# A change to a kernel

A Trainium2 kernel in Tile. Each change is traced through the code before it is run; then its result is given, and at the end why.

## The inputs

From the reference program:

~~~python
D_MODEL = 1024
BATCH = 1
SEQ = 512
DEPTH = 2
GRID_W = 64
CTX_LEN = 256
MIX_WIDTH = D_MODEL
NA_HEADS = 6
NA_HEAD_DIM = 64
NA_WIDTH = NA_HEADS * NA_HEAD_DIM
NA_WIN_H = 8
NA_WIN_W = 16
NA_QBLOCK = 16
NA_STRIP = NA_QBLOCK + NA_WIN_W
DIFF_HEADS = 4
DIFF_QK_DIM = 48
DIFF_V_DIM = 2 * DIFF_QK_DIM
DIFF_WIDTH = DIFF_HEADS * DIFF_V_DIM
DIFF_QBLOCK = 128
ROPE_BASE = 10000.0
CONV_WIDTH = MIX_WIDTH - NA_WIDTH - DIFF_WIDTH
CONV_TAPS = 31
COL_SPLITS = (NA_WIDTH, NA_WIDTH, DIFF_WIDTH, DIFF_WIDTH,
              NA_WIDTH, NA_WIDTH, DIFF_WIDTH, DIFF_WIDTH,
              CONV_WIDTH, CONV_WIDTH, CONV_WIDTH)
IN_COLS = 4 * NA_WIDTH + 4 * DIFF_WIDTH + 3 * CONV_WIDTH
EPS = 1e-6
NEG_INF = -1e30
CHUNK = 64
NORM_EPS = 1e-6
FFN_HALF = 0.5
D_FF = 2816
A_HEAD_DIM = 64
A_WIDTH = D_MODEL // 2
A_HEADS = A_WIDTH // A_HEAD_DIM
W_LORA = 64
A_LORA = 64
G_LORA = 128
GN_EPS = 64e-5
A_PROJ = 3 * A_WIDTH + W_LORA + A_LORA + G_LORA
B_WIDTH = D_MODEL // 2
B_BLOCKS = 8
def setup_inputs(seed=0):
    out = dict(first_inputs(seed))
    for name, value in second_inputs(seed + 1).items():
        if name != "x":
            out[name + "_2"] = value
    return out
def setup_inputs(seed=0):
    import zlib
    import numpy as np
    out = dict(_drawn_inputs(seed))
    spreads = {}
    factors = {'na_rpb': 8.0,
     'diff_lq1': 3.847,
     'diff_lk1': 3.18,
     'conv_b': 3.907,
     'conv_ln_b': 6.978,
     'l0_k_k_2': 34.151,
     'l0_k_a_2': 4.872,
     'l0_lnx_b_2': 5.23,
     'l0_gate_a_b_2': 8.0,
     'l0_gate_x_b_2': 8.0,
     'l0_ffn2_post_g_2': 3.397,
     'l1_ffn1_post_g_2': 3.596,
     'l1_ffn2_pre_g_2': 3.256,
     'l1_ffn2_post_g_2': 4.622,
     'l1_mix_post_g_2': 3.031}
    for name, (base, spread) in spreads.items():
        noise = np.random.default_rng([zlib.crc32(name.encode()), seed]).standard_normal(out[name].shape)
        drawn = base * np.exp(spread * noise) if base else spread * noise
        out[name] = __import__('jax').numpy.asarray(drawn.astype(out[name].dtype))
    for name, factor in factors.items():
        out[name] = (out[name] * factor).astype(out[name].dtype)
    return out
~~~

## The kernel

This version passes the check below. Parts that the changes do not touch are left out, as marked.

~~~python
import math
from collections import deque
from contextlib import ExitStack
from itertools import chain, islice
import numpy as np
import concourse.bass as bass
import concourse.tile as tile
from concourse import mybir
F32 = mybir.dt.float32
F32R = mybir.dt.float32r
BF16 = mybir.dt.bfloat16
I32 = mybir.dt.int32
# ... lines 13 to 15 left out
PSUM = bass.MemoryType.PSUM
D = 1024
T = 512
TC = 256
FF = 2816
NT = 4
KC = 8
NEG = -1e30
NBLK = ((0, 2), (0, 3), (1, 4), (2, 4))
NB0 = (0, 2, 5, 8)
def pack_feat(w):
    K, N = w.shape
    return w.reshape(K // 128, 128, N // 128, 128).transpose(2, 1, 0, 3).reshape(N // 128, 128, K)
def pack_tok(w, kcs):
    K, N = w.shape
# ... lines 31 to 66 left out
def na_bias(rpb):
# ... lines 68 to 71 left out
    for b, (lo, hi) in enumerate(NBLK):
        for kb in range(lo, hi):
            qc = b * 16 + np.arange(16)
            kc = kb * 16 + np.arange(16)
            st = np.clip(qc - 8, 0, 48)
            ok = (kc[None, :] >= st[:, None]) & (kc[None, :] < st[:, None] + 16)
            dc = np.clip(kc[None, :] - qc[:, None] + 15, 0, 30)
# ... lines 79 to 96 left out
        self.parts, self.at, self.n = [], {}, 0
    def add(self, name, a):
        self.at[name] = (self.n, self.n + a.shape[1])
# ... lines 100 to 109 left out
def layout(inp):
    i = {k: np.asarray(v) for k, v in inp.items()}
    f32 = np.float32
    A = {'x': perm_tokens(i['x'][0]), 'ctx': i['ctx'][0]}
# ... lines 114 to 135 left out
    before = (p[None, :] < p[:, None]).astype(f32)
# ... lines 137 to 179 left out
    A = {n: np.ascontiguousarray(a) for n, a in A.items()}
# ... lines 181 to 206 left out
class Kern:
# ... lines 208 to 222 left out
        self.ident = self.k('ident')
# ... lines 224 to 227 left out
        self.plan, self.ready, self.flip = deque(), deque(), 0
# ... lines 229 to 236 left out
    def mm(self):
        return self.mmp.tile([128, 512], F32, name="mm", tag="mm")
    def gm(self):
        return self.mmp.tile([128, 512], F32, name="gm", tag="gm")
    def bank(self):
        self.flip ^= 1
        return self.mm() if self.flip else self.gm()
# ... lines 244 to 275 left out
    def wform(self, name, i, part, extra):
        nc, H = self.nc, 512
# ... lines 278 to 317 left out
    def rsqrt(self, ss, scale, eps, w=1, floor=None, pool=None):
# ... lines 319 to 351 left out
    def pre_g(self, x, t, g, nat=False):
# ... lines 353 to 361 left out
        for hf, p in enumerate(ps):
            k0 = hf * 4
            if nat:
                pv = p.rearrange("p (k r c) -> p k r c", k=4, r=8)
                ho = hh[:, k0:k0 + 4, :].rearrange("p k (r b c) -> p k r b c", r=8, b=4)[:, :, :, t, :]
                lo = hl[:, k0:k0 + 4, :].rearrange("p k (r b c) -> p k r b c", r=8, b=4)[:, :, :, t, :]
            else:
                pv = p.rearrange("p (k c) -> p k c", k=4)
# ... lines 370 to 385 left out
        nc.scalar.activation(xn, x, AF.Copy, scale=r)
# ... lines 387 to 397 left out
    def first_start(self, tiles, m):
        nc = self.nc
        fl = Filler()
        with self.tc.tile_pool(name="fs", bufs=1) as fs, self.tc.tile_pool(name="fw", bufs=8) as self.raws:
# ... lines 402 to 430 left out
            def apply(half):
                for k in range(half * 4, half * 4 + 4):
                    for i, hh, hl, cs in ((0, self.hh, self.hl, slice(0, T)), (1, self.ch, self.cl, slice(T, T + TC))):
                        h, A, B = hT[:, k, cs], m[:, i, 8 + k:9 + k], m[:, i, k:k + 1]
# ... lines 435 to 459 left out
    def gemm_tok_g(self, src, base, nk, streams, done, late0=2):
        nc = self.nc
        ch = out_chunks(nk)
# ... lines 463 to 504 left out
    def post_done(self, xs, g, half, next_pre, part, store=None):
        nc = self.nc
        st, last, old = {}, [iter(())], [iter(())]
# ... lines 508 to 570 left out
        pr = fp.tile([128, 3, 256], F32, name="pr", tag="pr", bufs=2)[:, 0:2].rearrange("p a n -> p (a n)")
# ... lines 572 to 579 left out
    def hidden_fast(self, get, fp, tp, t, ah, al):
# ... lines 581 to 584 left out
        z = fp.tile([128, 3, 256], F32, name="pr", tag="pr", bufs=2)
        p1 = tp.tile([128, 1, 256], F32, name="p1", tag="p1", bufs=2)
# ... lines 587 to 607 left out
        pr = z[:, 1:3].rearrange("p a n -> p (a n)")
# ... lines 609 to 613 left out
        self.gp, self.gu, self.first = tp, [], True
# ... lines 615 to 657 left out
    def mods(self, l, m, groups):
        nc = self.nc
        cv = self.cvec.rearrange("p k s t -> p k (s t)")
        for n in groups:
            g = MOD[n]
            p = self.gm()
            for c in range(4):
                w = self.get(f'w_mod{l}', n * 4 + c)
                for wi in range(2 if w[1] is not None else 1):
                    for k in range(2):
                        cc = cv if w[1] is not None else self.cfull
# ... lines 669 to 675 left out
    def mod_columns(self, l, m, g, rows, p):
# ... lines 677 to 682 left out
        if g in (2, 3):
            b = self.v(f'g_pre{l}')[:, g * 4 - 8:g * 4 - 4].unsqueeze(1).to_broadcast([128, 2, 4])
# ... lines 685 to 687 left out
    def gate_row(self, m, i, l, tag):
# ... lines 689 to 691 left out
        for hf in range(2):
            p = self.mm()
            for k in range(4):
                c = 16 + hf * 4 + k
                nc.tensor.matmul(p[:, k * 128:(k + 1) * 128], m[:, i, c:c + 1].to_broadcast([128, 128]), self.ident, start=True, stop=True)
            nc.vector.tensor_tensor(g[:, hf * 512:(hf + 1) * 512], r[:, hf * 512:(hf + 1) * 512], p, ALU.mult)
        return g
    def first_proj_tok(self, name, upd, evac, mod=None):
# ... lines 700 to 703 left out
        for c in range(4):
            w = self.get(name, c)
            for t, p in enumerate(ps):
                hx = (self.hh, self.hl) if t < 4 else (self.ch, self.cl)
# ... lines 708 to 714 left out
            if mod:
                l, m, n = mod
                w = self.get(f'w_mod{l}', n * 4 + c)
                q = self.mm()
# ... lines 719 to 721 left out
                nc.scalar.copy(self.mrow4[c * 32:c * 32 + 4], q[0:4])
                if c == 3:
                    self.mod_columns(l, m, MOD[n], self.mrow4, self.mm())
            yield
    def first_proj_feat(self, name, i, upd, evac):
# ... lines 727 to 729 left out
        evac(p, slice(0, T))
        yield 24 * 216
        if upd:
            p = self.gm()[:, :TC]
            self.gemm_feat(p, w, self.ch, self.cl)
            evac(p, slice(T, T + TC))
# ... lines 736 to 751 left out
    def first_layer(self, l, qk, xcs, m, mnext):
# ... lines 753 to 758 left out
        with self.tc.tile_pool(name=f"ap{l}", bufs=1) as ap:
# ... lines 760 to 795 left out
            for i in range(2):
                wa, wb = self.get(f'cv_a{l}', i), self.get(f'cv_b{l}', i)
                for n, z, y in zs:
                    hx = (self.hh, self.hl) if n == T else (self.ch, self.cl)
                    pa, pb = self.gm()[:, :n], self.mm()[:, :n]
# ... lines 801 to 803 left out
                    nc.scalar.activation(th, pb, AF.Tanh, scale=0.5)
                    zo = z[:, i, 15:15 + n]
                    if n == T:
                        for b in range(4):
                            bs = slice(b * 128, (b + 1) * 128)
# ... lines 809 to 812 left out
            def conv():
                cw = self.v(f'conv_w{l}')
                for n, z, y in zs:
                    for i in range(2):
# ... lines 817 to 824 left out
                        nc.scalar.activation(o, o, AF.Identity, bias=self.v(f'conv_b{l}', i), scale=0.5)
                    nt = n // 128
                    st = ap.tile([128, 4, 6], F32, name="bst", tag="bst")
                    mv = ap.tile([128, 4, 2], F32, name="bmv", tag="bmv")
                    yn = z.rearrange("p i n -> p (i n)")[:, 0:2 * n].rearrange("p (t f) -> p t f", f=256)
                    pss = [self.mm() for _ in range(nt // 2)]
                    for t in range(nt):
                        p = pss[t // 2][:, (t % 2) * 256:(t % 2) * 256 + 256]
                        for i in range(2):
                            nc.tensor.transpose(p[:, i * 128:(i + 1) * 128], y[:, i, t * 128:(t + 1) * 128], self.ident)
                    for t in range(nt):
                        p = pss[t // 2][:, (t % 2) * 256:(t % 2) * 256 + 256]
                        nc.vector.bn_stats(st[:, t], p)
                        nc.vector.bn_aggr(mv[:, t], st[:, t])
# ... lines 839 to 843 left out
                    for i in range(2):
                        p = self.mm()
                        for t in range(nt):
                            nc.tensor.transpose(p[:, t * 128:(t + 1) * 128], yn[:, t, i * 128:(i + 1) * 128], self.ident)
                        sw = y[:, i]
                        nc.scalar.activation(sw, p[:, :n], AF.Silu, bias=self.v(f'conv_ln_b{l}', i), scale=self.v(f'conv_ln_g{l}', i))
# ... lines 850 to 856 left out
            def silu(g):
                def evac(p, cs):
                    nc.scalar.activation(g[:, cs], p, AF.Tanh, scale=0.5)
# ... lines 860 to 862 left out
            def roped(dst):
                def evac(t, p):
                    o = dst(t).rearrange("p (g n) -> p g n", g=8)[:, :, 0:48]
                    p8 = p.rearrange("p (g n) -> p g n", g=8)
                    if t >= 4:
                        nc.scalar.copy(o, p8)
                        return
                    t2 = eroom()[:, :384].rearrange("p (g n) -> p g n", g=8)
                    C = rope[:, t * 96:t * 96 + 48].unsqueeze(1).to_broadcast([128, 8, 48])
                    nc.vector.tensor_tensor(o, p8, C, ALU.mult)
                    for h in range(2):
                        for b in range(2):
                            c, d = h * 24 + b * 12, h * 24 + 12 - b * 12
                            S = rope[:, t * 96 + 48 + c:t * 96 + 60 + c].unsqueeze(1).to_broadcast([128, 8, 12])
                            nc.vector.tensor_tensor(t2[:, :, c:c + 12], p8[:, :, d:d + 12], S, ALU.mult)
# ... lines 878 to 882 left out
            def kparts(k, p, cs):
                for h in range(2):
                    r, o = slice(h * 64, h * 64 + 64), slice(64 - h * 64, 128 - h * 64)
                    nc.scalar.copy(k[r, h, cs], p[r])
                    nc.vector.tensor_tensor(k[o, h, cs], p[r], k[r, h, cs].bitcast(F32), ALU.subtract)
            def qparts(q, ql, p, cs, scale):
                part = int(cs.start >= T)
                q, ql, cs = q[part], ql[part], slice(cs.start - part * T, cs.stop - part * T)
                for h in range(2):
                    r, o = slice(h * 64, h * 64 + 64), slice(64 - h * 64, 128 - h * 64)
                    nc.scalar.activation(q[r, h, cs], p[r], AF.Copy, scale=scale)
                    nc.scalar.activation(q[o, h, cs], p[r], AF.Copy, scale=scale)
                    nc.vector.scalar_tensor_tensor(ql[r, h, cs], p[r], scale, q[r, h, cs].bitcast(F32), ALU.mult, ALU.subtract)
# ... lines 896 to 903 left out
            def scores(dst, op, h, t, cs):
                k, q, ql = op
                qs = slice(t % 4 * 128, t % 4 * 128 + 128)
                nc.tensor.matmul(dst, q[t // 4][:, h, qs], k[:, h, cs], start=True, stop=False)
                nc.tensor.matmul(dst, ql[t // 4][:, h, qs], k[:, h, cs], start=False, stop=True)
            class Diff:
                scale = 48 ** -0.5
# ... lines 911 to 914 left out
                def prep(s, h):
                    op = Diff.ops[h] = operands()
                    for src, ts, parts in ((lambda t: ktok[:, t], ((0, 4), (4, 6)), lambda p, cs: kparts(op[0], p, cs)),
                                           (lambda t: qtok[t], ((4, 6), (0, 4))[0 if upd else 1:], lambda p, cs: qparts(op[1], op[2], p, cs, 1.0))):
                        for t0, t1 in ts:
                            p = self.mm()
                            for t in range(t0, t1):
                                nc.tensor.transpose(p[:, (t - t0) * 128:(t - t0 + 1) * 128], src(t)[:, h * 128:(h + 1) * 128], self.ident)
                            parts(p[:, :(t1 - t0) * 128], slice(t0 * 128, t1 * 128))
                            yield
                def S(s):
                    s.s = []
                    for m in range(2):
                        z = self.acc().rearrange("p a n -> p (a n)")
                        for c0, c1 in ((0, 512), (512, 768)) if s.t < 4 else ((512, 768),):
                            scores(z[:, c0:c1], Diff.ops[s.h], m, s.t, slice(c0, c1))
                        s.s.append(z)
                def soft(s):
# ... lines 933 to 935 left out
                    for m in range(2):
                        nc.vector.tensor_reduce(mx[:, m:m + 1], s.s[m][:, k0:768], AX.X, ALU.max)
                        nc.vector.tensor_scalar(mx[:, m:m + 1], mx[:, m:m + 1], -s.scale, None, ALU.mult)
                    for m in range(2):
                        nc.scalar.activation(s.e[m][:, k0:768], s.s[m][:, k0:768], AF.Exp, bias=mx[:, m:m + 1], scale=s.scale, accum_out=sm[:, m:m + 1])
# ... lines 941 to 947 left out
                def tr(s):
                    s.w = troom(768).rearrange("p (b n) -> p b n", b=6)
                    for b0, b1 in ((0, 4), (4, 6)) if s.t < 4 else ((4, 6),):
                        p = self.mm()
                        for b in range(b0, b1):
                            nc.tensor.transpose(p[:, (b - b0) * 128:(b - b0 + 1) * 128], s.e[:, b * 128:(b + 1) * 128], self.ident)
                        nc.scalar.copy(s.w[:, b0:b1].rearrange("p b n -> p (b n)"), p[:, :(b1 - b0) * 128])
                def C(s):
                    p = self.mm()
# ... lines 957 to 960 left out
                    nc.scalar.activation(o, p[:, :96], AF.Copy, scale=s.r)
                    j = eroom()
                    nc.scalar.activation(j[:, :96], o, AF.Square, accum_out=dss[:, s.t * 4 + s.h:s.t * 4 + s.h + 1])
            class Local:
# ... lines 965 to 969 left out
                def S(s):
# ... lines 971 to 975 left out
                    for h in range(2):
                        z = self.acc().rearrange("p a n -> p (a n)")
                        if s.nl:
                            scores(z[:, 512 - s.nl:512], Local.ops[s.pr], h, s.t, slice(s.lo * 128, s.hi * 128))
                        scores(z[:, 512:768], Local.ops[s.pr], h, s.t, slice(512, 768))
                        s.s.append(z)
                def soft(s):
# ... lines 983 to 985 left out
                    for h in range(2):
                        z = s.s[h][:, 768 - n:768]
                        if s.nl:
                            nc.vector.tensor_tensor_reduce(out=s.e[h][:, :n], in0=z, in1=s.bias[:, h, 640 - n:640], op0=ALU.add, op1=ALU.max,
                                                           scale=1.0, scalar=NEG, accum_out=mx[:, h:h + 1])
# ... lines 991 to 1002 left out
                def tr(s):
                    s.w = troom(1280).rearrange("p (b h n) -> p b h n", b=5, h=2)
                    nb = s.hi - s.lo + 2
                    for b0 in range(0, nb, 2):
                        b1 = min(b0 + 2, nb)
                        p = self.mm()
                        for b in range(b0, b1):
                            for h in range(2):
                                c = ((b - b0) * 2 + h) * 128
                                nc.tensor.transpose(p[:, c:c + 128], s.e[h][:, b * 128:(b + 1) * 128], self.ident)
                        (nc.scalar.copy if b0 < 4 else nc.vector.tensor_copy)(s.w[:, b0:b1].rearrange("p b h n -> p (b h n)"), p[:, :(b1 - b0) * 256])
                def C(s):
                    p = self.mm()
# ... lines 1016 to 1019 left out
                    for h in range(2):
                        r = slice(h * 64, h * 64 + 64)
# ... lines 1022 to 1038 left out
            def diff_norm():
                r = self.rsqrt(dss, 1.0 / 96, 1e-6, nq * 4)
                for t in range(nq):
# ... lines 1042 to 1044 left out
                    p = self.mm()
                    for i in range(3):
                        nc.tensor.transpose(p[:, i * 128:(i + 1) * 128], qtok[t][:, i * 128:(i + 1) * 128], self.ident)
# ... lines 1048 to 1050 left out
            def collect(g, k, scale):
                for hh, hl, cs in [(self.hh, self.hl, slice(0, T))] + ([(self.ch, self.cl, slice(T, W))] if upd else []):
                    if scale == 1.0:
                        self.split(hh[:, k], hl[:, k], g[:, cs])
                    else:
                        nc.scalar.activation(hh[:, k], g[:, cs], AF.Copy, scale=scale)
                        nc.vector.scalar_tensor_tensor(hl[:, k], g[:, cs], scale, hh[:, k].bitcast(F32), ALU.mult, ALU.subtract)
# ... lines 1058 to 1070 left out
            for n, (nm, up, ev) in enumerate((('df_k', True, roped(lambda t: ktok[:, t])), ('df_q', upd, roped(lambda t: qtok[t])),
                               ('df_v', True, lambda t, p: nc.scalar.copy(vdf[:, t], p)),
                               ('na_v', True, lambda t, p: nc.scalar.copy(vna[:, t], p)))):
                for _ in self.first_proj_tok(f'{nm}{l}', up, ev, (1, mnext, n) if upd else (1, m, n + 2) if n > 1 else None):
# ... lines 1075 to 1086 left out
            def up(f, *args):
                with self.tc.high_priority(offset=0):
                    f(*args)
            for n, u in enumerate(units):
# ... lines 1091 to 1109 left out
                up(u.S)
                up(u.soft)
                if n:
                    up(units[n - 1].norm)
                if isinstance(u, Diff) and u.h < 3:
                    if n % nq == nq - pace['prep']:
                        pre = Diff.prep(None, u.h + 1)
                    up(next, pre, None)
                fl.run(pace['part'])
                if n >= LT:
                    up(units[n - LT].tr)
                fl.run(1 - pace['part'])
                if n >= LT:
                    up(units[n - LT].C)
# ... lines 1124 to 1137 left out
    def stick(self, sp, oh, ol, out):
        nc, a = self.nc, self.a
        zero = sp.tile([128, 1], F32, name="zero")
        nc.vector.memset(zero, 0.0)
        one, nought = nc.gpsimd.to_reg(1.0), nc.gpsimd.to_reg(0.0)
# ... lines 1143 to 1150 left out
        def qkv(pr):
            p = yield from proj('sv', pr)
            vf = sp.tile([128, T], F32, name="vf", tag="vf")
            nc.scalar.copy(vf, p)
            p = yield from proj('sk', pr)
            k = [sp.tile([128, T], F32R, name="k" + z, tag="k" + z, bufs=2) for z in 'hl']
            self.split(k[0], k[1], p)
            p = self.gm()
            for t in range(NT):
                nc.tensor.transpose(p[:, t * 128:(t + 1) * 128], vf[:, t * 128:(t + 1) * 128], self.ident)
            v = [sp.tile([128, T], F32R, name="v" + z, tag="v" + z, bufs=3) for z in 'hl']
# ... lines 1162 to 1164 left out
            q = [sp.tile([128, T], F32R, name="q" + z, tag="q" + z, bufs=2) for z in 'hl']
            self.split(q[0], q[1], p)
            ops[pr] = q, k, v
        class Unit:
            def __init__(s, pr, i):
                s.pr, s.i, s.n = pr, i, 128 * (i + 1)
            def S(s):
                q, k, _ = ops[s.pr]
                n, qs = s.n, slice(s.i * 128, (s.i + 1) * 128)
                z = self.acc()
                for x, y in ((0, 0), (0, 1), (1, 0)):
                    for h in range(2):
                        r = slice(h * 64, h * 64 + 64)
                        nc.tensor.matmul(z[:, h, :n], q[x][r, qs], k[y][r, :n], start=(x + y == 0), stop=(x == 1))
                b = s.b = sp.tile([128, 2, T], F32, name="b", tag="b", bufs=3)
                o = s.o = sp.tile([128, 2, T], F32, name="o", tag="o", bufs=2)
                nc.scalar.activation(o[:, :, :n], z[:, :, :n], AF.Sigmoid, scale=-0.125)
                nc.scalar.activation(b[:, :, :n], z[:, :, :n], AF.Sigmoid, scale=0.125)
                d = slice(n - 128, n)
# ... lines 1184 to 1186 left out
            def soft(s):
                b, o, n = s.b, s.o, s.n
                for h in range(2):
                    ro = o[:, h, :n][:, ::-1]
                    nc.vector.tensor_tensor_scan(ro, ro, zero.to_broadcast([128, n]), 1.0, ALU.mult, ALU.add)
                nc.vector.tensor_tensor(b[:, :, :n - 1], b[:, :, :n - 1], o[:, :, 1:n], ALU.mult)
            def tr(s, w):
                for k0 in range(0, s.i + 1, 2):
                    k1 = min(k0 + 2, s.i + 1)
                    p = self.mm()
                    for kb in range(k0, k1):
                        for h in range(2):
                            c = ((kb - k0) * 2 + h) * 128
                            nc.tensor.transpose(p[:, c:c + 128], s.b[:, h, kb * 128:(kb + 1) * 128], self.ident)
                    pv = p.rearrange("p (k h n) -> p k h n", k=2, h=2)[:, :k1 - k0]
                    self.split(w[0][:, k0:k1, :, s.i % 2], w[1][:, k0:k1, :, s.i % 2], pv)
        prm = lambda u: u.rearrange("p (b r c) -> p r b c", r=8, b=4)
        def C(pr, j, w):
# ... lines 1205 to 1207 left out
            for h in range(2):
                todo = [(kb, x, y) for kb in range(last + 1) for x, y in ((0, 0), (0, 1), (1, 0))]
                todo.append(todo.pop(2))
                for n, (kb, x, y) in enumerate(todo):
                    cs = slice(128 if kb == last else 0, 256)
                    m = w[y][:, kb, h].rearrange("p i n -> p (i n)")[:, cs]
                    nc.tensor.matmul(p[:, h, cs], v[x][:, kb * 128:(kb + 1) * 128], m, start=(n == 0), stop=(n == len(todo) - 1))
            for h in range(2):
                hs = slice(h * 64, h * 64 + 64)
                nat = p[hs, h].rearrange("p (r b c) -> p r b c", r=4, b=4)
                self.split(prm(oh[hs, pr])[:, 4 * j:4 * j + 4], prm(ol[hs, pr])[:, 4 * j:4 * j + 4], nat)
# ... lines 1219 to 1226 left out
        for n in range(len(units) + LAG):
            if n in (28, 32):
                fl.set(islice(out, 6), 6 * 1300, 4)
            if n < len(units):
                units[n].S()
# ... lines 1232 to 1234 left out
            if 0 <= n - 2 < len(units):
                u = units[n - 2]
                if u.i % 2:
                    w = [sp.tile([128, u.i + 1, 2, 2, 128], F32R, name=f"w{u.i}{z}", tag=f"w{u.i}{z}") for z in 'hl']
# ... lines 1239 to 1245 left out
    def even(self, sp, oh, ol, room, out):
# ... lines 1247 to 1257 left out
        ch = lambda u: u.rearrange("p (c n) -> p c n", c=8)
        H = [slice(0, 64), slice(64, 128)]
        omu = sp.tile([128, 14], F32, name="omu")
        nc.vector.tensor_scalar(omu, self.v('mu'), -1.0, 1.0, ALU.mult, ALU.add)
        hv = sp.tile([128, 5, 4], F32, name="hv")
        for j, n in enumerate(('w0', 'a0', 'k_a', 'gate_a_b', 'gate_x_b')):
            nc.vector.tensor_scalar(hv[:, j], self.v(n), 0.5, None, ALU.mult)
        lm = sp.tile([128, 4, 4], F32, name="lm")
# ... lines 1266 to 1271 left out
        sp2 = sp.tile([128, 2, 4], F32, name="sp2")
        nc.vector.tensor_scalar(sp2[:, 0], lm[:, 3], 2.0, None, ALU.mult)
        nc.vector.tensor_scalar(sp2[:, 1], lm[:, 3], -4.0, None, ALU.mult)
        def big(name, bufs=1):
            return sp.tile([128, T], F32, name=name, tag=name, bufs=bufs)
        def tmp(name):
            return sp.tile([128, T], F32, name="w", tag="w", bufs=5)
        def tmp2(name):
            return sp.tile([128, T], F32, name="u", tag="u", bufs=2)
# ... lines 1281 to 1286 left out
            return p
        def shifted(j, name):
            p = yield from proj(j)
            s_ = sp.tile([128, T + 1], F32, name="shl", tag="shl")
            nc.gpsimd.memset(s_[:, 0:1], 0.0)
            nc.scalar.activation(s_[:, 1:], p, AF.Copy, scale=self.v('mu', j))
            o = room[:, 2048 + ne:2560 + ne] if name == "glo" else big(name, 2 if name == 'v' else 1)
            nc.vector.scalar_tensor_tensor(o, p, omu[:, j:j + 1], s_[:, :T], ALU.mult, ALU.add)
            return o
        lora = yield_all(shifted(12, "lora"))
        nc.scalar.activation(lora[0:64], lora[0:64], AF.Tanh)
        glo = yield_all(shifted(13, "glo"))
        nc.scalar.activation(glo, glo, AF.Tanh, scale=0.5)
# ... lines 1300 to 1305 stand in the diff
        def prep(pr, bank):
            s = st[pr]
            r, k, v = s['r'], s['k'], s['v']
            ps = slice(pr * 128, (pr + 1) * 128)
            pw = bank()
            nc.tensor.matmul(pw, wa2[0:64, ps], lora[0:64], start=True, stop=True)
            cs = tmp("cs")
            nc.scalar.activation(cs, pw, AF.Tanh, bias=hv[:, 0, pr:pr + 1], scale=0.5)
            pa = bank()
            nc.tensor.matmul(pa, wa2[64:128, ps], lora[64:128], start=True, stop=True)
            ta = tmp("ta")
            nc.scalar.activation(ta, pa, AF.Tanh, bias=hv[:, 1, pr:pr + 1], scale=0.5)
            sq = tmp("sq")
            nc.scalar.activation(sq, k, AF.Square, scale=self.v('k_k', pr))
            yield 1700
            nc.vector.tensor_scalar(cs, cs, 0.5, 0.5, ALU.mult, ALU.add)
            for g in (slice(0, 256), slice(256, 512)):
                nc.vector.tensor_tensor_scan(cs[:, g], E('run'), cs[:, g], 0.0, ALU.mult, ALU.add)
            Dx = sp.tile([128, 8, 65], F32, name="Dx", tag="Dx")
            nc.gpsimd.memset(Dx[:, :, 0:1], 1.0)
            nc.scalar.activation(Dx[:, :, 1:], ch(cs), AF.Exp, scale=-cdec)
            dc = s['dc'] = sp.tile([128, 8], F32, name="dc", tag="dc", bufs=2)
            nc.gpsimd.tensor_copy(dc, Dx[:, :, 64])
            Di = tmp("Di")
            nc.scalar.activation(Di, cs, AF.Exp, scale=cdec)
            pn = bank()
            for t in range(NT):
                nc.tensor.matmul(pn[:, t * 2:t * 2 + 2], sq[:, t * 128:(t + 1) * 128], E('head'), start=True, stop=True)
            nr = self.rsqrt(pn[:, 0:8], None, None, 8, floor=1e-24, pool=False)
            yield 1700
            pt = bank()
            for t in range(NT):
                nc.tensor.transpose(pt[0:2, t * 128:(t + 1) * 128], nr[:, t * 2:t * 2 + 2], self.ident)
            nT = tmp("nT")[0:2]
            nc.vector.tensor_copy(nT, pt[0:2])
            yield 900
            pk = bank()
            nc.tensor.matmul(pk, E('heads')[0:2, :], nT, start=True, stop=True)
# ... lines 1344 to 1354 stand in the diff
            nc.vector.scalar_tensor_tensor(be, be, 0.5, Di, ALU.mult, ALU.mult)
            kh = ta
            nc.vector.tensor_scalar(kh, ta, -1.0, hv[:, 2, pr:pr + 1], ALU.add, ALU.mult)
            nc.vector.scalar_tensor_tensor(kh, kh, 1.0, k, ALU.add, ALU.mult)
            yield 2000
            kt = sq
            nc.vector.tensor_tensor(kt, kh, Di, ALU.mult)
            nc.vector.scalar_tensor_tensor(kh, r, self.v('r_k', pr), kh, ALU.mult, ALU.mult)
            MTa = s['MTa'] = sp.tile([128, 8, 64], F32, name="MTa", tag="MTa")
# ... lines 1364 to 1378 stand in the diff
                d = tmp("d")[:, 0:256].rearrange("p (c n) -> p c n", c=4)
                nc.gpsimd.tensor_tensor(d, MTa[:, cs], E('diag').unsqueeze(1).to_broadcast([128, 4, 64]), ALU.mult)
# ... lines 1381 to 1391 stand in the diff
            bv = s['bv'] = bvs[pr % 3]
            nc.vector.tensor_tensor(bv, pb, v, ALU.mult)
            yield 900
            s.update(be=be, kt=kt)
# ... lines 1396 to 1415 stand in the diff
            MTa, Z = s['MTa'], s['Z']
            half = lambda n, b=1: [sp.tile([128, 4, 64], F32, name=f"{n}{g}", tag=f"{n}{g}", bufs=b) for g in range(2)]
            X, Y = half("X"), half("Y", 2)
            s['Y'] = Y
            bc = lambda u: u.unsqueeze(1).to_broadcast([128, 4, 64])
            eq = E('eq16')
            R = []
            for g in range(2):
                R.append(self.acc())
                for c in range(2):
                    x = tmp("R")
                    nc.vector.tensor_tensor(x.rearrange("p (n i) -> p n i", i=16), Z[:, g * 4 + c * 2:g * 4 + c * 2 + 2].rearrange("p c t -> p (c t)").unsqueeze(2).to_broadcast([128, 32, 16]),
                                            eq.unsqueeze(1).to_broadcast([128, 32, 16]), ALU.mult)
# ... lines 1429 to 1431 left out
            for i in range(1, 15):
                for g in range(2):
                    z = Z[:, g * 4:g * 4 + 4]
                    n = 15 - i
                    x = sp.tile([128, 4, 14], F32, name="zx", tag="zx", bufs=2)[:, :, :n]
                    nc.vector.tensor_tensor(x, R[g][:, :, i + 1:, i], z[:, :, i:i + 1].to_broadcast([128, 4, n]), ALU.mult)
# ... lines 1438 to 1440 left out
            nc.vector.tensor_tensor(Z, Z, eq.unsqueeze(1).to_broadcast([128, 8, 16]), ALU.add)
            dg = E('diag').rearrange("p (b t) -> p b t", b=4)
            for g in range(2):
                for b in range(4):
                    nc.gpsimd.tensor_tensor(Y[g][:, :, b * 16:b * 16 + 16], Z[:, g * 4:g * 4 + 4], dg[:, b].unsqueeze(1).to_broadcast([128, 4, 16]), ALU.mult)
                nc.vector.transpose(X[g].rearrange("p c n -> p (c n)"), Y[g].rearrange("p c n -> p (c n)"))
            yield
            ch4 = lambda u: u.rearrange("p (c n) -> p c n", c=4)
            def times(out, lt, rhs):
                for c in range(4):
                    for h in H:
                        nc.tensor.matmul(out[h, c], lt(h, c), rhs(h, c), start=True, stop=True)
            for b in (16, 32):
                for g in range(2):
                    q = self.acc()
                    p = ch4(q[:, 1, 0:256])
                    times(p, lambda h, c: MTa[h, g * 4 + c], lambda h, c: X[g][h, c])
                    Tm = sp.tile([128, 4, 64], F32, name="Tm", tag="Tm", bufs=2)
                    nc.vector.tensor_tensor(Tm, p, bc(E(f'lev{b}')), ALU.mult)
                    p = ch4(q[:, 0, 0:256])
                    times(p, lambda h, c: Tm[h, c], lambda h, c: Y[g][h, c])
                    nc.vector.tensor_tensor(Y[g], Y[g], p, ALU.add)
                    if b == 16:
                        nc.vector.transpose(X[g].rearrange("p c n -> p (c n)"), Y[g].rearrange("p c n -> p (c n)"))
# ... lines 1465 to 1506 stand in the diff
                nc.vector.bn_stats(bs[:, c], ya[:, c])
            for c in range(8):
                nc.vector.bn_aggr(mv[:, c], bs[:, c])
            yield 1700
            rs = self.rsqrt(mv[:, :, 1], 1.0, 64e-5, 8, pool=True)
            nc.vector.tensor_tensor(ya, ya, mv[:, :, 0:1].to_broadcast([128, 8, 64]), ALU.subtract)
            nc.vector.tensor_tensor(ya, ya, rs.unsqueeze(2).to_broadcast([128, 8, 64]), ALU.mult)
            yield 1700
        def finish(pr):
            s = st[pr]
            ya, bv = s['y'], s['bv']
# ... lines 1518 to 1526 stand in the diff
            yield 1800
            pg = self.gm()
            nc.tensor.matmul(pg, g2[:, ps], glo, start=True, stop=True)
            nc.vector.tensor_tensor(yf, yf, pg, ALU.mult)
            self.split(prm(oh[:, row]), prm(ol[:, row]), nat(yf))
            yield 1100
        ru = {}
        def lru_x(j):
            p = yield from proj(14 + j)
            xb = sp.tile([128, T + 3], F32, name="xb", tag="xb")
            nc.gpsimd.memset(xb[:, 0:3], 0.0)
            nc.scalar.copy(xb[:, 3:], p)
# ... lines 1539 to 1544 left out
        def lru(j):
            js = slice(j * 128, (j + 1) * 128)
# ... lines 1547 to 1554 left out
            nc.scalar.activation(t2, pa, AF.Tanh, bias=hv[:, 3, j:j + 1], scale=0.5)
            a = sp.tile([128, T], F32, name="la", tag="la")
            nc.scalar.activation(a, t2, AF.Exp, bias=sp2[:, 1, j:j + 1], scale=sp2[:, 1, j:j + 1])
            nc.scalar.activation(t2, t2, AF.Tanh, bias=sp2[:, 0, j:j + 1], scale=sp2[:, 0, j:j + 1])
# ... lines 1559 to 1561 left out
            nc.scalar.activation(ti, px, AF.Tanh, bias=hv[:, 4, j:j + 1], scale=0.5)
            yield 1700
            nc.vector.scalar_tensor_tensor(ti, ti, 1.0, xc, ALU.add, ALU.mult)
            nc.scalar.activation(t2, t2, AF.Sqrt, scale=0.25)
# ... lines 1566 to 1575 left out
        def high(g, by=100):
            while True:
                with self.tc.high_priority(offset=by):
                    if next(g, g) is g:
                        return
                yield
        def steps(*gens):
            gens = list(gens)
            while gens:
                for g in list(gens):
                    if next(g, gens) is gens:
# ... lines 1587 to 1602 left out
        for _ in chain(high(prep(0, self.mm)), steps(high(inverse(0)), tokens(0, self.mm))):
# ... lines 1604 to 1617 left out
def body(nc, tc, a, vat, kat, stages=None):
    names = ['A0', 'A1', 'F01', 'M0', 'F02', 'F11', 'M1', 'F12']
    first, last = (0, 7) if stages is None else (names.index(stages[0]), names.index(stages[1]))
    run = lambda n: first <= names.index(n) <= last
    with ExitStack() as es:
        K = Kern(nc, tc, a, vat, kat, es)
# ... lines 1624 to 1631 left out
        else:
            with ExitStack() as fs:
                fx = K.fx = fs.enter_context(tc.tile_pool(name="fx", bufs=1))
                K.rope = fx.tile([128, 384], F32, name="rope")
                nc.gpsimd.dma_start(K.rope, a['rope'])
                K.ch = fx.tile([128, KC, TC], F32R, name="ch")
# ... lines 1638 to 1650 left out
                for l in range(2):
# ... lines 1652 to 1660 left out
                    with ExitStack() as bs:
# ... lines 1662 to 1666 left out
                        streams = [(K.hh, K.hl, t, t) for t in range(NT)] + ([(K.ch, K.cl, t, 4 + t) for t in range(2)] if upd else [])
                        tiles = xs() + ([xc[:, t, :] for t in range(2)] if upd else [])
                        def next_pre(xx, t):
# ... lines 1670 to 1673 left out
                            return K.pre_mod(xx, t - 4, m2[:, 1, 8:16], m2[:, 1, 0:8], K.ch, K.cl)
# ... lines 1675 to 1699 left out
        def pre(name, nat):
            if name is None:
# ... lines 1702 to 1704 left out
        def ffn(name, nxt, nat):
            nonlocal x
            with ExitStack() as bs:
                K.open_boundary(bs)
                with ExitStack() as f:
                    fp = f.enter_context(tc.tile_pool(name="fp", bufs=1))
                    ts = ExitStack()
                    tp = ts.enter_context(tc.tile_pool(name="tp", bufs=1))
# ... lines 1713 to 1715 left out
                    def back():
                        nonlocal x
                        ts.close()
                        K.xp = f.enter_context(tc.tile_pool(name="xp", bufs=1))
# ... lines 1720 to 1723 left out
        def mixer(name, f, w, nxt, spill):
            nonlocal x
            with ExitStack() as ms:
# ... lines 1727 to 1734 left out
                with tc.tile_pool(name="sp", bufs=1) as sp:
                    if spill:
                        xstore(x)
                        f(sp, oh, ol, xt().rearrange("p t d -> p (t d)"), g)
                    else:
                        f(sp, oh, ol, g)
# ... lines 1741 to 1777 left out
~~~

## The check

Each version is built for the chip and then run in the instruction-level simulator with its race detector on. The run must end, and the outputs must be finite and agree with the reference within bounds. A version can fail by a data race, a semaphore race, a deadlock, NaN or inf, wrong values, a read of memory that it has not written, or a refusal by the build. The simulator fills memory that was never written with NaN and refuses most reads of bytes that still belong to an earlier tile. Tile gives a tile its slot at its first write; tiles of one tag take their slots in the order in which the code first writes them, while other ready work may be reordered; a deadlock over slots is found when the kernel is built. The race detector takes semaphore waits and drains, with what follows from them, as order. Queue order serves between TensorE's matmuls and transposes, except in the row-tile case below; on another engine it does not order a compute instruction's write after an earlier compute instruction's read, whatever the distance. It also counts as data races, when nothing orders them, two engines on one PSUM bank and 32-partition quadrant, reads included; two matmuls from different row tiles of one tiling mode into one bank and quadrant; and two Pool instructions in which different Q7 cores both read or both write the same 16 partitions, the cores being counted from each operand's start partition. A wait on an engine's compute instruction covers its earlier compute instructions. Most reads of SBUF or PSUM bytes last written under another tensor's name are refused, padding included.

## Change 1, to the kernel above

~~~diff
--- before.py
+++ after.py
@@ -1300,6 +1300,9 @@
         nc.vector.tensor_scalar(glo, glo, 0.5, 0.5, ALU.mult, ALU.add)
         cdec = math.exp(-0.5)
         st = {}
+        Sb = [sp.tile([128, 128], F32, name=f"Sb{i}") for i in range(2)]
+        for z in Sb:
+            nc.gpsimd.memset(z, 0.0)
         bvs = [big("bv0"), big("bv1"), room[:, 2560 + ne:3072 + ne]]
         def rkv(pr, n):
             st.setdefault(pr, {})[n] = yield from shifted('rkv'.index(n) * 4 + pr, n)
@@ -1344,11 +1347,9 @@
             kk = tmp("kk")
             nc.vector.scalar_tensor_tensor(kk, k, self.v('k_k', pr), pk, ALU.mult, ALU.mult)
             yield 900
-            g = sp.tile([128, 2, 8, 2, 64], F32, name="G", tag="G", bufs=2)
-            G = s['G'] = [g[:, 0], g[:, 1]]
-            for h in range(2):
-                nc.vector.scalar_tensor_tensor(G[h][H[h], :, 0], ch(kk)[H[h]], -1.0, Dx[H[h], :, 0:64], ALU.mult, ALU.mult)
-                nc.gpsimd.tensor_tensor(G[h][H[h], :, 1], ch(r)[H[h]], Dx[H[h], :, 1:], ALU.mult)
+            G = s['G'] = sp.tile([128, 8, 2, 64], F32, name="G", tag="G", bufs=2)
+            nc.vector.scalar_tensor_tensor(G[:, :, 0], ch(kk), -1.0, Dx[:, :, 0:64], ALU.mult, ALU.mult)
+            nc.vector.tensor_tensor(G[:, :, 1], ch(r), Dx[:, :, 1:], ALU.mult)
             yield 1100
             be = cs
             nc.vector.scalar_tensor_tensor(be, ta, 1.0, kk, ALU.add, ALU.mult)
@@ -1364,15 +1365,14 @@
             MTr = s['MTr'] = sp.tile([128, 8, 64], F32, name="MTr", tag="MTr", bufs=2)
             Z = s['Z'] = sp.tile([128, 8, 16], F32, name="Z", tag="Z")
             up = E('upper')
-            def products(z, flip, g):
-                m = bank().rearrange("p (c j n) -> p c j n", c=4, j=2)
-                for c in range(4):
-                    for h in range(2):
-                        cc = g * 4 + c
-                        nc.tensor.matmul(m[H[h ^ flip], c], z[H[h], cc * 64:(cc + 1) * 64], G[h][H[h], cc], start=True, stop=True)
+            KT = s['KT'] = sp.tile([128, 8, 2, 64], F32, name="KT", tag="KT", bufs=2)
+            def products(z, g):
+                m = bank().rearrange("p (q j n) -> p q j n", q=4, j=2)
+                for c in range(8):
+                    nc.tensor.matmul(m[H[c % 2], c // 2], z[H[g], c * 64:(c + 1) * 64], G[H[g], c], start=True, stop=True)
                 return m
             for g in range(2):
-                m = products(be, 0, g)
+                m = products(be, g)
                 cs = slice(g * 4, g * 4 + 4)
                 nc.vector.tensor_tensor(MTa[:, cs], m[:, :, 0], up[:, 0:64].unsqueeze(1).to_broadcast([128, 4, 64]), ALU.mult)
                 nc.vector.tensor_tensor(MTr[:, cs], m[:, :, 1], up[:, 64:128].unsqueeze(1).to_broadcast([128, 4, 64]), ALU.mult)
@@ -1381,11 +1381,9 @@
                 nc.vector.tensor_reduce(Z[:, cs], d.rearrange("p c (b t) -> p c t b", b=4), AX.X, ALU.add)
                 yield 1800
             for g in range(2):
-                m = products(kt, 1, g)
-                for h in range(2):
-                    o = 1 - h
-                    nc.vector.tensor_tensor(G[h][H[o], g * 4:g * 4 + 4].rearrange("p c j n -> p c (j n)"), m[H[o]].rearrange("p c j n -> p c (j n)"),
-                                            up[H[o]].unsqueeze(1).to_broadcast([64, 4, 128]), ALU.mult)
+                m = products(kt, g)
+                nc.vector.tensor_tensor(KT[:, g * 4:g * 4 + 4].rearrange("p c j n -> p c (j n)"), m.rearrange("p c j n -> p c (j n)"),
+                                        up.unsqueeze(1).to_broadcast([128, 4, 128]), ALU.mult)
                 yield 1800
             pb = bank()
             nc.tensor.matmul(pb, E('block'), kh, start=True, stop=True)
@@ -1396,20 +1394,20 @@
         def tokens(pr, bank):
             s = st[pr]
             be, kt, v, dc = (s[n] for n in ('be', 'kt', 'v', 'dc'))
-            B = s['B'] = sp.tile([128, 2, 8, 64], F32, name="B", tag="B", bufs=2)
-            VS = s['VS'] = sp.tile([128, 2, 8, 64], F32, name="VS", tag="VS", bufs=2)
-            for z, dst, flip in ((be, B, 0), (kt, B, 1), (v, VS, 1)):
-                if z is not v:
-                    nc.gpsimd.tensor_tensor(ch(z), ch(z), dc.unsqueeze(2).to_broadcast([128, 8, 64]), ALU.mult)
+            for z in (be, kt):
+                nc.gpsimd.tensor_tensor(ch(z), ch(z), dc.unsqueeze(2).to_broadcast([128, 8, 64]), ALU.mult)
             yield 10
-            for z, dst, flip in ((v, VS, 1), (be, B, 0), (kt, B, 1)):
+            for z, n in ((v, 'V'), (be, 'Bb'), (kt, 'Bk')):
                 p = bank()
                 for t in range(4):
                     nc.tensor.transpose(p[:, t * 128:(t + 1) * 128], z[:, t * 128:(t + 1) * 128], self.ident)
-                pv = p.rearrange("p (t h n) -> p t h n", t=4, h=2)
-                for par in range(2):
-                    for h in range(2):
-                        (nc.scalar.copy if par else nc.vector.tensor_copy)(dst[H[h ^ flip], h, par::2], pv[H[par], :, h])
+                if n == 'V':
+                    d = s[n] = sp.tile([128, 9, 64], F32, name=n, tag=n, bufs=2)
+                    nc.gpsimd.memset(d[:, 8], 0.0)
+                    nc.scalar.copy(d[:, 0:8].rearrange("p b n -> p (b n)"), p)
+                else:
+                    d = s[n] = sp.tile([128, 4, 128], F32, name=n, tag=n, bufs=2)
+                    nc.scalar.copy(d.rearrange("p t n -> p (t n)"), p)
                 yield 1500
         def inverse(pr):
             s = st[pr]
@@ -1465,42 +1463,48 @@
                     yield
         def recur(pr):
             s = st[pr]
-            G, VS, Y, MTr, B, dc = (s[n] for n in ('G', 'VS', 'Y', 'MTr', 'B', 'dc'))
-            ya = s['y'] = sp.tile([128, 8, 64], F32, name="ya", tag="ya", bufs=2)
+            G, KT, V, Y, MTr, Bb, Bk, dc = (s[n] for n in ('G', 'KT', 'V', 'Y', 'MTr', 'Bb', 'Bk', 'dc'))
+            ya = s['y'] = sp.tile([128, 4, 128], F32, name="ya", tag="ya", bufs=2)
             SD = None
+            hs = [slice(0, 64), slice(64, 128)]
+            j2 = lambda u: u.rearrange("p j n -> p (j n)")
             for c in range(8):
-                pc, py = self.mm(), self.mm()
-                for j, p in ((0, pc), (1, py)):
-                    for h in range(2):
-                        kr = slice(0, 128) if c else H[1 - h]
-                        nc.tensor.matmul(p[H[h], 0:64], G[h][kr, c, j], VS[kr, h, c], start=True, stop=j == 0)
-                Xs = sp.tile([128, 64], F32, name="Xs", tag="Xs", bufs=2)
-                nc.scalar.copy(Xs, pc[:, 0:64])
+                t, L = c // 2, H[c % 2]
+                p1, p2 = self.mm(), self.mm()
+                nc.tensor.matmul(p1[:, 0:128], j2(KT[L, t]), V[L, 2 * t::8 - 2 * t], start=True, stop=False)
+                nc.tensor.matmul(p1[:, 64:128], j2(KT[L, 4 + t]), V[L, 2 * t + 1], start=False, stop=c == 0)
+                if c:
+                    nc.tensor.matmul(p1[:, 0:128], j2(G[:, c]), Sb[c % 2], start=False, stop=True)
+                Xs = sp.tile([128, 128], F32, name="Xs", tag="Xs")
+                nc.scalar.copy(Xs[L], p1[0:64, 0:128])
                 yield
                 for h in range(2):
-                    nc.tensor.matmul(pc[H[h], 64:128], Y[c // 4][H[h], c % 4], Xs[H[h]], start=True, stop=True)
-                for h in range(2):
-                    nc.scalar.copy(VS[H[h], h, c], pc[H[h], 64:128])
+                    nc.tensor.matmul(p2[L, hs[h]], Y[h][L, t], Xs[L, hs[h]], start=True, stop=True)
+                if c < 7:
+                    for h in range(2):
+                        nc.tensor.matmul(p2[H[h], 128:192], Bk[L, t, hs[h]], V[L, 2 * t + h], start=True, stop=False)
+                U = sp.tile([128, 128], F32, name="U", tag="U")
+                nc.scalar.copy(U[L], p2[L, 0:128])
                 yield
                 if c < 7:
                     for h in range(2):
-                        nc.tensor.matmul(pc[H[h], 128:192], B[:, h, c], VS[:, h, c], start=True, stop=True)
+                        nc.tensor.matmul(p2[H[h], 128:192], Bb[L, t, hs[h]], U[L, hs[h]], start=False, stop=True)
                 for h in range(2):
-                    nc.tensor.matmul(py[H[h], 0:64], MTr[H[h], c], VS[H[h], h, c], start=False, stop=True)
+                    nc.tensor.matmul(p1[64:128, 128 + h * 64:192 + h * 64], MTr[L, h * 4 + t], U[L, hs[h]], start=True, stop=True)
                 if c < 7:
+                    S = Sb[(c + 1) % 2]
                     for h in range(2):
                         if SD is None:
-                            nc.vector.tensor_copy(VS[H[h], h, c + 1], pc[H[h], 128:192])
+                            nc.vector.tensor_copy(S[H[h], hs[h]], p2[H[h], 128:192])
                         else:
-                            nc.vector.tensor_tensor(VS[H[h], h, c + 1], pc[H[h], 128:192], SD[H[h]], ALU.add)
+                            nc.vector.tensor_tensor(S[H[h], hs[h]], p2[H[h], 128:192], SD[H[h], hs[h]], ALU.add)
                 if c < 6:
-                    SD = sp.tile([128, 64], F32, name="SD", tag="SD", bufs=2)
-                    for h in range(2):
-                        nc.scalar.activation(SD[H[h]], VS[H[h], h, c + 1], AF.Copy, scale=dc[H[h], c + 1:c + 2])
-                nc.scalar.copy(ya[:, c], py[:, 0:64])
+                    SD = sp.tile([128, 128], F32, name="SD", tag="SD")
+                    nc.scalar.activation(SD, S, AF.Copy, scale=dc[:, c + 1:c + 2])
+                nc.vector.tensor_tensor(ya[L, t], p1[64:128, 0:128], p1[64:128, 128:256], ALU.add)
                 yield
         def norm(pr):
-            ya = st[pr]['y']
+            ya = st[pr]['y'].rearrange("p t (h n) -> p (t h) n", h=2)
             bs = sp.tile([128, 8, 6], F32, name="gst", tag="gst")
             mv = sp.tile([128, 8, 2], F32, name="gmv", tag="gmv")
             for c in range(8):
@@ -1518,9 +1522,8 @@
             ps = slice(pr * 128, (pr + 1) * 128)
             row = 3 + pr if pr < 3 else 7
             pf = self.gm()
-            for c in range(8):
-                for h in H:
-                    nc.tensor.matmul(pf[h, c * 64:(c + 1) * 64], ya[h, c], self.ident[h, h], start=True, stop=True)
+            for t in range(4):
+                nc.tensor.transpose(pf[:, t * 128:(t + 1) * 128], ya[:, t], self.ident)
             yf = tmp2("yf")
             nc.scalar.activation(yf, pf, AF.Identity, bias=self.v('lnx_b', pr), scale=self.v('lnx_g', pr))
             nc.gpsimd.tensor_tensor(yf, yf, bv, ALU.add)
~~~

### Trace

1. The diff, hunk by hunk.
 - Hunk 1: adds `Sb0` and `Sb1`, [128,128] F32, zeroed by Pool.
 - Hunk 2: `G` becomes one [128,8,2,64] tile, both heads on partitions. Both writes are now on VectorE.
 - Hunk 3: adds tag `KT` [128,8,2,64], bufs 2. `products(z, g)` takes head g and places chunk c at partitions `H[c % 2]`, block `c // 2`.
 - Hunk 4: the second `products` result goes to `KT`.
 - Hunk 5: `B`/`VS` become `V` [128,9,64], `Bb` and `Bk` [128,4,128], bufs 2.
 - Hunk 6: `recur` is rewritten over banks `p1`, `p2` with tiles `Xs`, `U`, `SD`. `ya` becomes [128,4,128].
 - Hunk 7: `finish` uses four transposes.

2. Does space grow? Per partition, old `G`, `B` and `VS` took 16384 + 8192 + 8192 = 32768 bytes. New `G` and `KT` take 8192 + 8192, `V` takes 4608, `Bb` and `Bk` take 4096 each, 29184 in all. `Sb` adds 1024 and `U` 512; `Xs` and `SD` keep 512 each. The sum shrinks by 2048 bytes.

3. `products`, g=0: c=0 writes `m[0:64, 0]` and c=1 writes `m[64:128, 0]`, up to c=7 at `m[64:128, 3]`. All eight contract over `H[0]`, so one bank sees one row tile. g=1 takes another `bank()` with row tile 64. Each output region is written once with `start=True`, so cleared bits cost nothing. `MTa[:, g*4+t]` then holds head g with chunk parity on partitions. `inverse` works blockwise on `MTa[h, g * 4 + c]`, so its `Y[g][parity, t]` agrees with `Y[h][L, t]` in `recur`.

4. Is `G` complete before it is read? Both VectorE writes cover all 128 partitions and both j. `KT[:, g*4:g*4+4]` for g=0,1 covers all eight blocks. Each write has one PSUM input (`m`) and one SBUF input (`up`).

5. `tokens`: transposing `v` gives tokens on partitions and (head, channel) in columns, so `V[L, 2*t+h]` is chunk 2t+parity of head h. The Pool memset fills `V[:, 8]` and the ScalarE copy fills blocks 0 to 7. `Bb` and `Bk` are filled whole from one bank.

6. `recur`, c=0: t=0, L=0:64. `V[L, 0::8]` picks blocks 0 and 8, so columns 0:64 get head 0 and 64:128 get zero. The next matmul, `start=False`, adds head 1 at 64:128. For c=7, t=3, `V[L, 6::2]` picks 6 and 8. The count is 2 for every t. The moving operand is [64,2,64] against an output of 128 columns, equal in elements.

7. Do `start` flags destroy a sum in `p1`? For c≥1 the `G` matmul closes the group, and the two `start=True` MTr matmuls follow. They clear bits, not data, over partitions 64:128 of the bank. Columns 0:128 receive no later accumulation, so their sum stays readable. For c=0 columns 0:64 never get `stop`, which the Trainium skill's PSUM page says has no observable effect on hardware.

8. `p2`: the order is Y for h=0,1, then Bk with `start=True` on `H[0]` and `H[1]`, then Bb with `start=False`. The two Bk starts lie in different quadrants, and both Y starts precede them. TensorE instructions on one bank keep queue order, so Bb adds to Bk. Every K=64 matmul in an iteration uses row tile L; the one K=128 matmul is of another tiling mode. The next iteration's opposite L uses the bank only after its slot is released.

9. State: at c=0 `Sb[1]` gets its two diagonal blocks, the rest staying zero from the memset. `SD` scales the whole tile. c=1 reads `Sb[1]` and writes `Sb[0]` plus `SD`; c=6 writes `Sb[1]`, which c=7 reads. `Xs`, `U` are written and read only on rows L. Whether two `recur` generators interleave on the shared `Sb` is decided in omitted lines.

10. The output line is `nc.vector.tensor_tensor(ya[L, t], p1[64:128, 0:128], p1[64:128, 128:256], ALU.add)`. Is it legal for VectorE? Both tensor inputs are slices of `p1`, which comes from `self.mm()`, a PSUM bank. The Trainium skill's PSUM page allows a VectorE instruction at most one tensor input from PSUM; given two, the chip reads the second as zeros without an error. Its exceptions are pointer scalars and the match pairs, and neither applies.

11. Was this sum formed differently before? The old code accumulated MTr into `py` with `start=False`, and `nc.scalar.copy(ya[:, c], py[:, 0:64])` read one operand. The printed VectorE lines, such as `tensor_tensor(Y[g], Y[g], p, ALU.add)`, take one PSUM input. The new line therefore brings in an operand form not used in the printed kernel. It runs on all eight c, for every pr. If it executes by the chip's rule, `ya` loses the whole MTr·U term, leaving finite but wrong values.

12. `norm`: `p t (h n) -> p (t h) n` merges strides 128 and 64 into eight groups of 64, one per token chunk and head. `finish`: transposing `ya[:, t]` restores [channel, token] order. Both agree with the new layout.

13. Weighing: layouts, bits, row tiles and state hold in the printed lines. The one certain fault is the VectorE add with both inputs in PSUM, met on every schedule. It is an operand combination the hardware does not allow, so refusal at build is forecast as the first failure. If the builder lets it through, the lost term would give wrong values. Passing would need this operand rule to be neither enforced nor modelled.

Verdict before the run: the build refuses it (chance of passing: 14 in 100).

### Result

The version was refused by the build.

~~~text
AssertionError: tensor_tensor: in0 and in1 cannot both be in PSUM; an instruction reads at most one non-scalar input from PSUM (copy one to SBUF first)
  line 1614, in even: for _ in steps(chain(high(prep(p + 1, lambda: self.acc()[:, 0])), steps(high(inverse(p + 1)), tokens(p + 1, self.gm))), high(recur(p), 60)):
  line 1589, in steps: if next(g, gens) is gens:
  line 1582, in high: if next(g, g) is g:
  line 1504, in recur: nc.vector.tensor_tensor(ya[L, t], p1[64:128, 0:128], p1[64:128, 128:256], ALU.add)
~~~

## Trying a fix

Step 10 already found this fault. The message's `tensor_tensor` at line 1504 in `recur` is the quoted add into `ya[L, t]`; its `in0` and `in1` are columns 0:128 and 128:256 of `p1`, both in PSUM. One addend must pass through SBUF first.

~~~diff
--- before.py
+++ after.py
@@ -1478,4 +1478,6 @@
                 Xs = sp.tile([128, 128], F32, name="Xs", tag="Xs")
                 nc.scalar.copy(Xs[L], p1[0:64, 0:128])
+                yp = sp.tile([128, 128], F32, name="yp", tag="yp")
+                nc.scalar.copy(yp[64:128], p1[64:128, 0:128])
                 yield
                 for h in range(2):
@@ -1502,5 +1504,5 @@
                     SD = sp.tile([128, 128], F32, name="SD", tag="SD")
                     nc.scalar.activation(SD, S, AF.Copy, scale=dc[:, c + 1:c + 2])
-                nc.vector.tensor_tensor(ya[L, t], p1[64:128, 0:128], p1[64:128, 128:256], ALU.add)
+                nc.vector.tensor_tensor(ya[L, t], yp[64:128], p1[64:128, 128:256], ALU.add)
                 yield
         def norm(pr):
~~~

The add now has one SBUF and one PSUM input, both starting at partition 64. ScalarE copies the first addend before the `MTr` matmuls clear the bank's bits, and only the written half of `yp` is read. The tile costs 512 bytes against the 2048 that step 2 counts as saved. Its single slot is released by the add of the same iteration. The build stopped at c=0, so later builds of `recur`, the races and the values remain untested. Chance of passing: 80 in 100.

The patched version passed the check.

The run confirms that with `yp` the build accepts the add and the version passes the check; it was not run on a chip. The patch cures the fault and keeps the change's layout, for one more ScalarE copy and 512 bytes. "One addend must pass through SBUF first" holds only while the VectorE add stays: before the change, `MTr` accumulated in PSUM with `start=False` and needed no add.

## Why change 1 failed

The deciding rule is the one-PSUM-input limit, stated by the build's message and by the Trainium skill's PSUM page for VectorE. Before the change these lines were protected because the `MTr` matmul accumulated into `py` with `start=False`, and `nc.scalar.copy(ya[:, c], py[:, 0:64])` read one operand. The new add stands under no condition in the loop over `c`, so the first trip to reach it already fails.

On a chip. The build refuses this version, so no program exists and nothing reaches a chip.

The trace in hindsight. Step 10 decided it, and step 11 rightly contrasted the old accumulation in `py`. The byte totals of step 2 recount to a net drop of 2048. Step 13 guessed that the builder enforces the limit; the message settles that. Step 9 left open whether two `recur` generators share `Sb`; the traceback line runs only `high(recur(p), 60)` beside `prep(p + 1)`, `inverse` and `tokens`, one `recur` in that call. The conclusions of steps 7 and 8 on `start` flags and row tiles were not run in the failing version. The patched version keeps those matmuls as they are and passes, but it reads columns 0:128 of `p1` before the `MTr` matmuls in program order, so step 7's point that the sum stays readable after them was not tested.

To carry over. For each Vector engine instruction that a change adds or alters, trace each tensor input to its pool, pointer scalars and the match pairs aside: at most one may be in PSUM. Where both are, copy one to SBUF first, or form the sum by accumulation in PSUM so that no such add is needed.
